# A change to a kernel

A Trainium2 kernel in raw Bass. Each change is traced through the code before it is run; then its result is given, and at the end why.

## The inputs

From the reference program:

~~~python
D_MODEL = 1024
BATCH = 1
SEQ = 1024
DEPTH = 1
CHUNK = 64
HEAD_DIM = 64
A_HEADS = 8
A_KV_HEADS = 2
A_GROUP = A_HEADS // A_KV_HEADS
WINDOW = 128
WINDOW_CHUNKS = WINDOW // CHUNK
BAND = WINDOW_CHUNKS * CHUNK
B_HEADS = 4
B_V_DIM = 2 * HEAD_DIM
Q_BLOCK = 128
A_Q = A_HEADS * HEAD_DIM
A_KV = A_KV_HEADS * HEAD_DIM
B_QK = B_HEADS * 2 * HEAD_DIM
B_V = B_HEADS * B_V_DIM
D_MIX = A_Q + B_V
D_IN = A_Q + 2 * A_KV + 2 * B_QK + B_V
SPLITS = [A_Q, A_Q + A_KV, A_Q + 2 * A_KV, A_Q + 2 * A_KV + B_QK, A_Q + 2 * A_KV + 2 * B_QK]
N_BUCKETS = 32
MAX_DISTANCE = 128
D_FF = 2816
CONV_WIDTH = 3
D_PLE = 256
NEG_INF = -1e30
EPS = 1e-6
kernel_name = 'hybrid_swa_sink_diffattn_convffn_block'
_drawn_inputs = setup_inputs
def setup_inputs(seed: int = 0) -> dict:
    key = jax.random.key(seed)
    ks = jax.random.split(key, 20)
    f32 = jnp.float32
    nrm = lambda k, shp, sc: jax.random.normal(k, shp, f32) * sc
    return {
        'x': nrm(ks[0], (BATCH, SEQ, D_MODEL), 1.0),
        'p': nrm(ks[1], (DEPTH, BATCH, SEQ, D_PLE), 1.0),
        'w_in': nrm(ks[2], (DEPTH, D_MODEL, D_IN), D_MODEL ** -0.5),
        'w_out': nrm(ks[3], (DEPTH, D_MIX, D_MODEL), D_MIX ** -0.5),
        'sinks': nrm(ks[4], (DEPTH, A_HEADS), 0.5),
        'lambda_q': nrm(ks[5], (DEPTH, 2, HEAD_DIM), 0.1),
        'lambda_k': nrm(ks[6], (DEPTH, 2, HEAD_DIM), 0.1),
        'subln_gain': 1.0 + nrm(ks[7], (DEPTH, B_V_DIM), 0.02),
        'rel_bias': nrm(ks[8], (N_BUCKETS, A_HEADS + B_HEADS), 0.5),
        'norm_mix': 1.0 + nrm(ks[9], (DEPTH, D_MODEL), 0.02),
        'norm_ffn': 1.0 + nrm(ks[10], (DEPTH, D_MODEL), 0.02),
        'norm_ple': 1.0 + nrm(ks[11], (DEPTH, D_MODEL), 0.02),
        'w_ffn_in': nrm(ks[12], (DEPTH, D_MODEL, 2 * D_FF), D_MODEL ** -0.5),
        'conv_w': nrm(ks[13], (DEPTH, CONV_WIDTH, D_FF), CONV_WIDTH ** -0.5),
        'conv_b': nrm(ks[14], (DEPTH, D_FF), 0.01),
        'w_ffn_out': nrm(ks[15], (DEPTH, D_FF, D_MODEL), D_FF ** -0.5),
        'w_ple': nrm(ks[16], (DEPTH, D_PLE, D_MODEL), D_PLE ** -0.5),
        'w_ple_gate': nrm(ks[17], (DEPTH, D_MODEL, D_MODEL), D_MODEL ** -0.5),
        'norm_final': 1.0 + nrm(ks[18], (D_MODEL,), 0.02),
    }
def setup_inputs(seed=0):
    import zlib
    import numpy as np
    out = dict(_drawn_inputs(seed))
    spreads = {}
    factors = {'sinks': 64.0,
     'subln_gain': 5.159,
     'norm_mix': 2.819,
     'norm_ffn': 4.352,
     'norm_ple': 64.0,
     'conv_b': 25.338,
     'norm_final': 8.444}
    for name, (base, spread) in spreads.items():
        noise = np.random.default_rng([zlib.crc32(name.encode()), seed]).standard_normal(out[name].shape)
        drawn = base * np.exp(spread * noise) if base else spread * noise
        out[name] = __import__('jax').numpy.asarray(drawn.astype(out[name].dtype))
    for name, factor in factors.items():
        out[name] = (out[name] * factor).astype(out[name].dtype)
    return out
~~~

## The kernel

This version passes the check below. Parts that the changes do not touch are left out, as marked.

~~~python
import math
from contextlib import ExitStack
import numpy as np
import concourse.bass as bass
from concourse import mybir
F32 = mybir.dt.float32
F32R = mybir.dt.float32r
ALU = mybir.AluOpType
ACT = mybir.ActivationFunctionType
AX = mybir.AxisListType
P = 128
D = 1024
SEQ = 1024
KD = D // P
NT = SEQ // P
CHUNK = 64
NCH = SEQ // CHUNK
HD = 64
AH, AKV, BH = 8, 2, 4
# ... lines 20 to 29 left out
HALF = 512
REL0 = 255
NREL = 384
# ... lines 33 to 48 left out
def build(nc, x, p, w_in, w_out, sinks, lambda_q, lambda_k, subln_gain, rel_bias, norm_mix, norm_ffn,
# ... lines 50 to 53 left out
    attn = ExitStack()
    late = ExitStack()
    def sb(stack, name, shape, dt=F32):
        return stack.enter_context(nc.sbuf_tensor(name, shape, dt))
# ... lines 58 to 61 left out
    first = ExitStack()
# ... lines 63 to 65 left out
    ident = sb(ctx, "ident", [P, P])
    cols = sb(ctx, "cols", [P, 4 * NF])
    stat = sb(ctx, "stat", [P, 64])
    ps = ctx.enter_context(nc.psum_tensor("ps", [P, 8, HALF], F32))
    psf = ps[:, :, :].rearrange("p b n -> p (b n)")
# ... lines 71 to 76 left out
    v_b = sb(attn, "v_b", [P, NT, BH, 2 * P], F32R)
    small = sb(attn, "small", [P, 64])
# ... lines 79 to 87 left out
    relb = sb(early, "relb", [NB, AH + BH])
    brow = sb(early, "brow", [AH + BH, NREL])
# ... lines 90 to 97 stand in the diff
    o_sb = sb(attn, "o_sb", [P, 2, P])
# ... lines 99 to 106 stand in the diff
    raws = [wv_raw[:, 0], wv_raw[:, 1], w_raw[:, :, :],
            xs0[:, 1, :].rearrange("p (k n) -> p k n", k=KD), wv_raw[:, 0]]
# ... lines 109 to 126 left out
    def bits(ap):
        return ap.bitcast(F32)
    def wo(k, part):
        if k < 2:
            return act_t[:, part, 2 + k, :]
        at = {4: (0, 1), 5: (2, 3), 6: (4, 5), 2: (11, 12), 3: (13, 14), 7: (10, 15)}[k][part] * D
# ... lines 133 to 219 left out
    S = type("S", (), sems)
    def ring(name, n):
        return [ctx.enter_context(nc.semaphore(f"{name}{k}")) for k in range(n)]
    x_loaded, wv_loaded, p_loaded = ring("x_loaded", 4), ring("wv_loaded", NF // 2), ring("p_loaded", 2)
    raw_loaded = ring("raw_loaded", 3)
    b_stored = ring("b_stored", 2)
# ... lines 226 to 230 left out
    for hh in range(BH):
# ... lines 232 to 235 left out
    FIRST_UNITS = 7
    w_count = np.cumsum([16 * len(t) for t in tiles]).tolist()
# ... lines 238 to 276 stand in the diff
        sl = slice(HALF * half, HALF * (half + 1))
        if j == 0:
            return k_a[:, part, sl]
# ... lines 280 to 300 left out
    def _(sp):
# ... lines 302 to 323 left out
        def load_w(j):
            if j == 0:
                sp.wait_ge(S.wv_lo, 3)
            else:
                sp.wait_ge(S.w_lo, j)
            at = 0
            for c, n in tiles[j]:
                sp.dma_start(w_raw[:, :, at:at + n], w_in_v[:, :, c:c + n]).then_inc(S.w_loaded, 16)
                at += n
# ... lines 333 to 338 left out
        sp.dma_start(bias_rows, bass.AP(brow[:, :].tensor, brow[:, :].offset,
                                        [list(brow[:, :].ap[0]), [0, P], [1, NREL]])).then_inc(S.brow_out, 16)
# ... lines 341 to 348 left out
        for hb in range(BH):
# ... lines 350 to 358 left out
        sp.dma_start(g_sub[:, :], row(subln_gain, P)).then_inc(S.bias_in, 16)
        sp.wait_ge(S.vlo, NT)
        sp.wait_ge(S.vhi, NT)
        sp.dma_start(bits(v_a[HD:P, NT:2 * NT]), bits(v_a[0:HD, 0:NT])).then_inc(S.vshift, 16)
        sp.dma_start(bits(v_a[0:HD, NT + 1:2 * NT]), bits(v_a[HD:P, 0:NT - 1])).then_inc(S.vshift, 16)
        for j in range(3, 6):
            load_w(j)
        for n in range(NA):
            sp.wait_ge(S.a_olo, n + 1)
            sp.dma_start(mix_a[n], bits(mst_a[0:HD])).then_inc(S.a_stored, 16)
# ... lines 369 to 372 left out
        def mix_a_back(kt, done):
            g, st = kt // 2, kt % 2
            for l in range(2):
                for e in range(2):
                    at = P * (2 * g + e)
                    sp.dma_start(bits(act_t[HD * e:HD * e + HD, l, kt, :]).rearrange("d (t q) -> d t q", q=P),
                                 mix_a[st * NT:(st + 1) * NT, :, l, at:at + P].rearrange("t d q -> d t q")
                                 ).then_inc(done, 16)
        def mix_b_back(hh, done):
            for l in range(2):
                sp.dma_start(bits(act_t[:, l, 4 + hh, :]).rearrange("d (i q) -> d i q", q=P),
                             mix_b[hh * NT:(hh + 1) * NT, :, l, :].rearrange("i d q -> d i q")).then_inc(done, 16)
        def residual(t):
            sp.dma_start(h[:, t, :], x[t * P:(t + 1) * P, :]).then_inc(x_again[t], 16)
        def load_wo(j):
            k = WO_ORDER[j]
            if j >= 3:
                sp.wait_ge(S.wo_lo, j - 2)
# ... lines 391 to 422 stand in the diff
                sp.wait_ge(S.s4, f - 1)
                sp.wait_ge(S.s3, f - 1)
            sp.dma_start(w_tile(f, 0).rearrange("p (k n) -> p k n", k=KD), w_fi[:, :, f * P:(f + 1) * P]
# ... lines 426 to 432 left out
        def store_u(f):
# ... lines 434 to 439 left out
            else:
                sp.wait_ge(S.u_st, 112 * q + 16)
                sp.dma_start(u_ops[1, q], u_buf(f)[:, 0:HALF]).then_inc(S.u_st, 16)
                sp.dma_start(u_ops[6, q], u_buf(f)[:, HALF:SEQ]).then_inc(S.u_st, 16)
# ... lines 444 to 451 left out
        sp.wait_ge(S.wo_lo, KD)
# ... lines 453 to 471 left out
        def load_b(n, q):
# ... lines 473 to 475 left out
            half = n % 2 if n <= 2 else n - 3
# ... lines 477 to 549 left out
        sp.wait_ge(b_stored[0], 16 * (VIA_DRAM // 2))
        sp.wait_ge(b_stored[1], 16 * (VIA_DRAM // 2))
    @block.gpsimd
    def _(pool):
        nc.gpsimd.memset(ident[:, :], 0.0).then_inc(S.pool_self, 1)
        nc.gpsimd.memset(stat[:, 63:64], -0.5).then_inc(S.pool_self, 1)
# ... lines 556 to 558 left out
        def power(src, dst, ready, done, n):
            pool.wait_ge(ready, n + 1)
            nc.gpsimd.tensor_tensor(dst, src, stat[:, 63:64], ALU.pow).then_inc(done, 1)
# ... lines 562 to 568 left out
        for n in range(NBS):
            o, st = o_t[:, :], 16 + 3 * (n % 2)
            pool.wait_ge(S.b_part, n + 1)
            if n >= 1:
                pool.wait_ge(S.b_y, n)
            nc.gpsimd.tensor_tensor(o, o_sb[:, 0, :], o_sb[:, 1, :], ALU.add).then_inc(S.b_sum, 1)
            pool.wait_ge(S.b_sq, n + 1)
            link(nc.gpsimd.tensor_scalar(stat[:, st + 1:st + 2], stat[:, st:st + 1], 1.0 / P, EPS, ALU.mult, ALU.add))
            link(nc.gpsimd.tensor_tensor(stat[:, st + 2:st + 3], stat[:, st + 1:st + 2], stat[:, 63:64], ALU.pow))
# ... lines 578 to 586 stand in the diff
            nc.gpsimd.tensor_tensor(dst, a, b, ALU.add).then_inc(done, 1)
        def s1(f):
            w_there(pool, f, 1)
            if f == 0:
                pool.wait_ge(S.oproj, 1)
# ... lines 592 to 667 left out
    def _(act):
        def copy(dst, src, done, scale=1.0):
            nc.scalar.activation(dst, src, ACT.Copy, scale=scale).then_inc(done, 1)
        def square(src, junk, acc, done):
            nc.scalar.activation(junk, src, ACT.Square, accum_out=acc).then_inc(done, 1)
# ... lines 673 to 682 left out
        for t in range(NT + 2):
# ... lines 684 to 706 left out
            if t >= 2:
                u = t - 2
                act.wait_ge(S.vproj, u + 1)
                nc.scalar.activation(v_b[:, u, 0:3, 0:P], ps[:, 4 + u % 2, 0:V_CUT].rearrange("p (h n) -> p h n", h=3),
                                     ACT.Copy)
# ... lines 712 to 718 stand in the diff
        act.wait_ge(S.consts_ready, 1)
        nc.scalar.activation(lamt[:, 2:4], lamt[:, 0:2], ACT.Exp).then_inc(S.act_self, 1)
        for u in range(FIRST_UNITS):
# ... lines 722 to 725 left out
        def after_unit(u):
            if u % 2 == 1 and next_w[0] < NTILE:
# ... lines 728 to 742 stand in the diff
            act.wait_ge(raw_loaded[x % 3], 16 * (x // 3 + 1))
            if x == 0:
                act.wait_ge(S.unit_done, NUNIT)
            if x == 2:
                act.wait_ge(S.b_scores, 2 * (NBS - NT))
            if x == 4:
                act.wait_ge(S.b_scores, 2 * NBS)
            if x == 5:
                act.wait_ge(S.b_pv, NBS)
            copy(wo(WO_ORDER[x], 0), raw[:, x % 3, :], S.wo_hi)
# ... lines 753 to 756 left out
        for n in range(NA + 3):
            o = 32 * (n % 2)
            if n >= 3:
                m = n - 3
                act.wait_ge(S.a_pv, m + 1)
                if m >= 1:
                    act.wait_ge(S.a_stored, 16 * m)
                copy(mst_a[0:HD, 0, :], ps[0:HD, 6 + m % 2, :], S.a_ohi)
# ... lines 765 to 771 stand in the diff
                    k0 = first_key(n, j % 2)
                    ex = e_a(n)[:, P * j + k0:P * (j + 1)]
                    nc.scalar.activation(ex, ex, ACT.Exp, bias=small[:, o + 4 + j:o + 5 + j],
# ... lines 775 to 826 stand in the diff
            elif k < RING:
                act.wait_ge(S.oproj, NT)
# ... lines 829 to 867 left out
        def x_hi(g, j):
# ... lines 869 to 874 left out
            elif g == 3:
                act.wait_ge(x_again[j], 32)
                act.wait_ge(x_again[j + 4], 32)
# ... lines 878 to 884 stand in the diff
                x_hi(1, 0)
# ... lines 886 to 900 left out
        def fill(n, f):
            for k in fills_after(nth[n, f]):
                op_hi(k)
# ... lines 904 to 1010 left out
    def _(dve):
# ... lines 1012 to 1016 left out
        def low(dst, src, hi, done, scale=None):
            if scale is None:
                ins = nc.vector.tensor_tensor(dst, src, hi.bitcast(F32), ALU.subtract)
            else:
                ins = nc.vector.scalar_tensor_tensor(out=dst, in0=src, scalar=scale, in1=hi.bitcast(F32),
                                                     op0=ALU.mult, op1=ALU.subtract)
            if done is not None:
                ins.then_inc(done, 1)
            return ins
        def mean_eps(src, dst, width, done):
            nc.vector.tensor_scalar(dst, src, 1.0 / width, EPS, ALU.mult, ALU.add).then_inc(done, 1)
# ... lines 1028 to 1034 left out
        for t in range(NT + 2):
# ... lines 1036 to 1041 left out
            if t < NT:
                dve.wait_ge(S.pow0, t + 1)
                nc.vector.scalar_tensor_tensor(out=xs0[:, t % 2, :], in0=x_in[:, t % 2, :],
                                               scalar=stat[:, 8 + t:9 + t], in1=g_mix[:, :],
                                               op0=ALU.mult, op1=ALU.mult).then_inc(S.xs0_ready, 1)
# ... lines 1047 to 1067 left out
        for j in range(2):
            nc.vector.tensor_tensor(lqk[:, j], lqk[:, j], lqk[:, 2 + j], ALU.mult).then_inc(S.dve_self, 1)
# ... lines 1070 to 1073 left out
        for e in range(2):
            rows = slice(HD * e, HD * e + HD)
            link(nc.vector.tensor_copy(
                sinkt[rows, 0:4].rearrange("p (s g) -> p s g", s=2),
# ... lines 1078 to 1084 stand in the diff
        split_w(1)
        for u in range(FIRST_UNITS):
# ... lines 1087 to 1099 left out
        for hb in range(BH):
            ins = nc.vector.tensor_scalar(bias_b[:, hb, :], bias_b[:, hb, :], farc[:, hb:hb + 1], -1.0,
                                          ALU.subtract, ALU.mult)
        link(ins)
# ... lines 1104 to 1112 stand in the diff
            link(nc.vector.reciprocal(small[:, o + 12:o + 14], small[:, o + 8:o + 10]))
# ... lines 1114 to 1130 stand in the diff
                nc.vector.tensor_tensor_reduce(
                    out=near, in0=near, in1=bias_b[:, hb, 2 * P - nw:2 * P], scale=1.0,
                    scalar=small[:, o + m:o + m + 1] if w > nw else HIGHEST, op0=ALU.add, op1=ALU.min,
                    accum_out=small[:, o + 2 + m:o + 3 + m]).then_inc(S.b_max, 1)
        def wo_low(x):
            dve.wait_ge(S.wo_hi, x + 1)
            low(wo(WO_ORDER[x], 1), raw[:, x % 3, :], wo(WO_ORDER[x], 0), S.wo_lo)
        def c_add(c):
            sl = slice(HALF * (c % 2), HALF * (c % 2 + 1))
            dve.wait_ge(x_again[c // 2], 16)
            dve.wait_ge(S.c_done, c + 1)
            nc.vector.tensor_tensor(h[:, c // 2, sl], ps[:, c_bank(c), :], h[:, c // 2, sl], ALU.add).then_inc(S.c_added, 1)
# ... lines 1143 to 1146 left out
        for n in range(NA + 3):
            if n < NA:
# ... lines 1149 to 1151 left out
                if n >= 3:
                    dve.wait_ge(S.a_turned, n - 2)
                for j in range(4):
                    g, c = j // 2, j % 2
                    k0 = first_key(n, c)
# ... lines 1157 to 1168 left out
                nc.vector.tensor_tensor(dif, neg, sink[0], ALU.add).then_inc(S.a_logits, 1)
            if n >= 3:
                m = n - 3
                dve.wait_ge(S.a_ohi, m + 1)
                low(mst_a[0:HD, 1, :], ps[0:HD, 6 + m % 2, :], mst_a[0:HD, 0, :], S.a_olo)
# ... lines 1174 to 1180 stand in the diff
                dve.wait_ge(S.a_exp, m + 1)
                link(nc.vector.tensor_tensor(small[:, o + 20:o + 24], small[:, o + 12:o + 16], small[:, o + 16:o + 20],
                                             ALU.add))
                link(nc.vector.reciprocal(small[:, o + 24:o + 28], small[:, o + 20:o + 24]))
                ex = e_a(m).rearrange("p (j k) -> p j k", j=4)
                nc.vector.tensor_tensor(ex, ex, small[:, o + 24:o + 28].unsqueeze(2).to_broadcast([P, 4, P]),
                                        ALU.mult).then_inc(S.a_probs, 1)
# ... lines 1188 to 1221 stand in the diff
            dve.wait_ge(S.s1, f + 1)
            w_there(dve, f, 0)
# ... lines 1224 to 1246 left out
        def x_lo(g, j):
# ... lines 1248 to 1250 left out
            if g <= 2:
                sl = slice((j + 4 * (g - 1)) * P, (j + 4 * (g - 1) + 1) * P)
                low(act_t[:, 1, :, sl], src.rearrange("p b (k n) -> p (b k) n", k=4), act_t[:, 0, :, sl], S.xlo1)
            elif g == 3:
                dst = hx[:, :, :].rearrange("p (u j) n -> p u j n", u=2)[:, :, j, :]
# ... lines 1256 to 1262 stand in the diff
            t, j, b = O_TILE[i], i // 2, 2 * (i % 2)
            if i == 2:
# ... lines 1265 to 1270 left out
            dve.wait_ge(S.oproj, i + 1)
            nc.vector.tensor_tensor(h[:, t, :], ps[:, b:b + 2, :].rearrange("p b n -> p (b n)"), h[:, t, :],
                                    ALU.add).then_inc(S.h_mid, 1)
# ... lines 1274 to 1276 left out
            nc.vector.scalar_tensor_tensor(out=xs[:, i % 2, :], in0=h[:, t, :], scalar=stat[:, 8 + i:9 + i],
                                           in1=g_ffn[:, :], op0=ALU.mult, op1=ALU.mult).then_inc(S.xs1_ready, 1)
# ... lines 1279 to 1291 left out
        def fill(n, f):
            for k in fills_after(nth[n, f]):
                op_lo(k)
        def c11(f):
# ... lines 1296 to 1299 left out
            nc.vector.tensor_tensor(a_buf[:, 2:2 + HALF], ps[:, bank_of[2], :], p1_buf, ALU.add).then_inc(S.c11, 1)
        def u2(f):
            pos(6, f)
            dve.wait_ge(S.p1_out, f + 1)
            nc.vector.tensor_tensor(u2_buf, ps[:, bank_of[6], :], p1_buf, ALU.add).then_inc(S.u2, 1)
# ... lines 1305 to 1451 left out
        for t in range(NT + 1):
            if t >= 1:
# ... lines 1454 to 1456 left out
                nc.vector.tensor_tensor(conv[:, :], ps[:, 5:7, :].rearrange("p b n -> p (b n)"), conv[:, :],
                                        ALU.mult).then_inc(S.gated, 1)
                dve.wait_ge(S.gated, m + 1)
                nc.vector.tensor_tensor(h[:, m, :], conv[:, :], h[:, m, :], ALU.add).then_inc(S.h_new, 1)
# ... lines 1461 to 1464 left out
            if t >= 1:
# ... lines 1466 to 1470 left out
                nc.vector.scalar_tensor_tensor(out=gel[:, :], in0=h[:, m, :], scalar=stat[:, 44 + m:45 + m],
                                               in1=g_fin, op0=ALU.mult, op1=ALU.mult).then_inc(S.o_ready, 1)
    @block.tensor
    def _(pe):
        def mm(dst, lhs, rhs, start, stop):
            return nc.tensor.matmul(dst, lhs, rhs, start=start, stop=stop)
        pe.wait_ge(S.ident_ready, 1)
        pe.wait_ge(S.cols_in, 32)
        nc.tensor.transpose(ps[:, 7, 0:4 * NF], prow[0:4 * NF, :], ident[0:4 * NF, 0:4 * NF]).then_inc(S.cols_t, 1)
        pe.wait_ge(S.onehot_in, 32)
        mm(ps[0:AH + BH, 6, 0:NREL], relb[:, :], oneh[:, :], True, True).then_inc(S.brow_t, 1)
# ... lines 1482 to 1486 left out
        for t in range(NT + 1):
# ... lines 1488 to 1492 left out
            if t >= 1:
# ... lines 1494 to 1501 left out
                for k in range(KD):
                    for n, (a, b) in enumerate(SPLIT3):
                        st, en = k == 0 and n == 0, k == KD - 1 and n == 2
                        lhs = act_t[:, a, k, u * P:(u + 1) * P]
# ... lines 1506 to 1514 stand in the diff
                if u < FIRST_UNITS:
                    if u >= 2:
# ... lines 1517 to 1539 stand in the diff
                             wo(k, b)[:, HALF * half:HALF * (half + 1)], k == 0 and n == 0, k == C_ROWS - 1 and n == 2)
            ins.then_inc(S.c_done, 1)
        def a_out(m, g, c):
            return ps[0:HD, 6 + m % 2, 2 * P * g:2 * P * (g + 1)].rearrange("d (e c q) -> d e c q", e=2, c=2)[:, :, c, :]
        for u in range(FIRST_UNITS):
            unit(u)
# ... lines 1546 to 1568 stand in the diff
                s, t = n // NT, n % NT
                if n >= 2:
# ... lines 1571 to 1573 left out
                for c in range(2):
                    ch = 2 * t + c
                    k0 = first_key(n, c)
# ... lines 1577 to 1583 left out
            if n >= 3:
                m = n - 3
                pe.wait_ge(S.a_tlo, m + 1)
                if m >= 2:
                    pe.wait_ge(S.a_olo, m - 1)
                if m == 0:
                    pe.wait_ge(S.vshift, 32)
                for g in range(2):
                    for c in range(2):
                        at = P * (2 * g + c)
                        if first_key(m, c):
                            kr, vt = slice(HD, P), NT
                        else:
# ... lines 1597 to 1603 stand in the diff
                pe.wait_ge(S.a_probs, m + 1)
                if m >= 1:
                    pe.wait_ge(S.a_tlo, m)
                for j in range(4):
# ... lines 1608 to 1654 stand in the diff
                if i == 0:
                    pe.wait_ge(S.wo_lo, WO_ORDER.index(k) + 1)
                    if k == 2:
                        pe.wait_ge(S.mix_23, 16 * 8)
                for n, (a, b) in enumerate(SPLIT3):
                    for half in range(2):
                        ins = mm(ps[:, 2 * (i % 2) + half, :], act_t[:, a, k, t * P:(t + 1) * P],
                                 wo(k, b)[:, HALF * half:HALF * (half + 1)],
# ... lines 1663 to 1668 stand in the diff
            return ins
        def x_turn(g, j):
# ... lines 1671 to 1680 left out
            elif g == 3:
                pe.wait_ge(S.t3_tok, j + 1)
                turn4(t_tmp[2], b)
# ... lines 1684 to 1693 stand in the diff
            oproj(i, O_ROWS[:1])
            if i == 2:
# ... lines 1696 to 1851 left out
def kernel(**inputs):
# ... lines 1853 to 1856 left out
    for name in _INS:
# ... lines 1858 to 1860 left out
        elif name not in ('rel_bias', 'norm_final'):
            a = a[0]
        arrays[f"in_{name}"] = np.ascontiguousarray(a)
        args.append(nc.dram_tensor(f"in_{name}", a.shape, F32, kind="ExternalInput").ap())
    oh = bucket_one_hot()
    arrays["in_onehot"] = oh
    args.append(nc.dram_tensor("in_onehot", oh.shape, F32, kind="ExternalInput").ap())
    args.append(nc.dram_tensor("out_0", (SEQ, D), F32, kind="ExternalOutput").ap())
    args.append(nc.dram_tensor("bias_rows", (AH + BH, P, NREL), F32).ap())
    args.append(nc.dram_tensor("mix_a", (2 * NT, HD, 2, HALF), F32).ap())
    args.append(nc.dram_tensor("mix_b", (BH * NT, P, 2, P), F32).ap())
# ... lines 1872 to 1874 left out
~~~

## The check

Each version is built for the chip and then run in the instruction-level simulator with its race detector on. The run must end, and the outputs must be finite and agree with the reference within bounds. A version can fail by a data race, a semaphore race, a deadlock, NaN or inf, wrong values, a read of memory that it has not written, or a refusal by the build. The simulator fills memory that was never written with NaN and refuses most reads of bytes that still belong to an earlier tile. The race detector takes semaphore waits and drains, with what follows from them, as order. Queue order serves between TensorE's matmuls and transposes, except in the row-tile case below; on another engine it does not order a compute instruction's write after an earlier compute instruction's read, whatever the distance. It also counts as data races, when nothing orders them, two engines on one PSUM bank and 32-partition quadrant, reads included; two matmuls from different row tiles of one tiling mode into one bank and quadrant; and two Pool instructions in which different Q7 cores both read or both write the same 16 partitions, the cores being counted from each operand's start partition. A wait on an engine's compute instruction covers its earlier compute instructions. Most reads of SBUF or PSUM bytes last written under another tensor's name are refused, padding included.

## Change 1, to the kernel above

~~~diff
--- before.py
+++ after.py
@@ -90,8 +90,13 @@
     lqk = sb(early, "lqk", [P, 4, HD])
     sink_row = sb(early, "sink_row", [P, AH])
     early.close()
-    e_t = sb(attn, "e_t", [P, 2, 2, SEQ])
-    a_t = sb(attn, "a_t", [P, 2, SEQ], F32R)
+    e_l = sb(attn, "e_l", [P, 2, SEQ])
+    e_s = sb(attn, "e_s", [P, 2, HALF])
+    other_a = ExitStack()
+    a_f = sb(other_a, "a_f", [P, 2, SEQ])
+    other_a.close()
+    a_l = sb(attn, "a_l", [P, 2, SEQ], F32R)
+    a_s = sb(attn, "a_s", [P, 2, HALF], F32R)
     bias_b = sb(attn, "bias_b", [P, BH, 2 * P])
     bias_a = sb(attn, "bias_a", [P, 2, 2, P])
     g_sub = sb(attn, "g_sub", [P, P])
@@ -99,8 +104,8 @@
     o_t = sb(attn, "o_t", [P, P])
     mst = sb(attn, "mst", [P, 2, 2, P], F32R)
     attn.close()
-    mst_a = a_t[:, :, HALF:2 * HALF]
-    y_t = [bias_a[:, 0, 0, :], bias_a[:, 0, 1, :]]
+    mst_a = a_s
+    y_t = [bias_a[:, 0, 0, :], bias_a[:, 0, 1, :], bias_a[:, 1, 1, :]]
     sq_out = bias_a[:, 1, 0, :]
     wv = wq[:, 2 * D:12 * D].rearrange("p (l k n) -> p l k n", l=2, k=KD)
     V_CUT = 3 * P
@@ -238,39 +243,58 @@
     NA, NBS = 2 * NT, BH * NT
     HALVES = 2 * (NUNIT - FIRST_UNITS)
     def a_fill(n):
-        return n if n < NA + 2 else None
-    def b_fill(n):
-        return NA + 2 + n if n < HALVES - NA - 2 else None
-    def turned_with(n):
-        if n % NT == 0:
-            return ()
-        ms = (n - 5, n - 4) if n % NT == 1 else (n - 4,)
-        return tuple(m for m in ms if 0 <= m < NBS)
-    def y_bank(n, m):
-        at = 5 * HALF + P * ((n - 1) % NT + 1 if n <= NBS else 0) + P * (m - turned_with(n)[0])
+        return n if n < NA + 3 else None
+    UNITS = [0, 1, 2, 3, 4, 5, 6, 7, 8, 9, 10, 11, 12, 13, 14, 15, 16, 17, 19, 18, 20, 21, 23, 22, 24, 25]
+    B_FILL = dict(zip((1, 2, 3, 5, 6, 7, 8, 9, 10, 11, 12, 13, 14, 15, 16, 17, 18, 19, 20), range(NA + 3, HALVES)))
+    BLOCKS = (7, 0, 6, 1, 5, 2, 4, 3)
+    def blk(n):
+        return n // NT, BLOCKS[n % NT]
+    def width(n):
+        return P * (BLOCKS[n % NT] + 1)
+    def sc_at(n, m):
+        i = BLOCKS[n % NT]
+        if n % 2 == 0:
+            return HALF + m * (2 * HALF if i >= 6 else width(n))
+        return 5 * HALF + m * width(n) if i <= 1 else HALF * (4 + m)
+    def one_bank(n):
+        return BLOCKS[n % NT] in (0, 1, 4, 5)
+    def pieces(at, w):
+        cuts = [0] + [x * HALF - at for x in range(1, 8) if 0 < x * HALF - at < w] + [w]
+        return list(zip(cuts[:-1], cuts[1:]))
+    def e_b(n, m):
+        return (e_s if n % 2 else e_l)[:, m, 0:width(n)]
+    def a_b(n):
+        return a_s if n % 2 else a_l
+    T_AT = 6 * HALF
+    yt = []
+    for k in range(NBS):
+        i = BLOCKS[k % NT]
+        room = min(2, (7 if k % 2 == 0 else 3) - i)
+        m0 = sum(len(v) for v in yt)
+        yt.append(tuple(range(m0, max(m0, min(m0 + room, k - 2)))))
+    m0 = sum(len(v) for v in yt)
+    yt += [tuple(range(m0, NBS - 2)), (NBS - 2,), (NBS - 1,)]
+    def y_bank(k, m):
+        at = T_AT + width(k) if k < NBS else HALF * (4, 5, 6)[k - NBS]
+        at += P * (m - yt[k][0])
         return psf[:, at:at + P]
     C_ROWS = 2
-    C_FROM = 22
+    C_FROM = 24
     VIA_DRAM = 2 * NT
     def c_units(n):
-        if n < C_FROM:
-            return ()
-        if n < NBS:
-            return (n - C_FROM,)
-        first = NBS - C_FROM + 2 * (n - NBS)
-        return tuple(c for c in (first, first + 1) if c < 2 * NT)
+        return (2 * (n - C_FROM), 2 * (n - C_FROM) + 1) if C_FROM <= n < NBS else ()
     def c_bank(c):
-        return c % 2 if c > NBS - C_FROM else 0
+        return 0
     O_ROWS = (4, 5, 6, 2, 3, 7)
     WO_ORDER = (0, 1) + O_ROWS
-    WO_SPLITS = {20: (0,), 21: (1,), 25: (2,), 26: (3,), NBS: (4,), NBS + 2: (5,), NBS + 3: (6,)}
+    WO_SPLITS = {21: (0,), 22: (1,), 23: (2,), 25: (3,), NBS - 1: (4,), NBS + 1: (5,), NBS + 2: (6,), NBS + 3: (7,)}
     def mix_dst(m, part):
-        hh, i = m // NT, m % NT
+        hh, i = blk(m)
         if m < VIA_DRAM:
             return mst[:, m % 2, part, 0:P]
         return act_t[:, part, 4 + hh, i * P:(i + 1) * P]
     def e_a(n):
-        return e_t[:, n % 3 // 2, n % 3 % 2, HALF:2 * HALF]
+        return a_f[:, 0, HALF:SEQ] if n % 3 == 2 else e_s[:, n % 3, :]
     def first_key(n, c):
         return HD if n % NT == 0 and c == 0 else 0
     def tile_dst(j, half, part):
@@ -391,32 +415,36 @@
             sp.dma_start(raw[:, j % 3, :], w_out[k * P:(k + 1) * P, :]).then_inc(raw_loaded[j % 3], 16)
         for n in range(VIA_DRAM):
             sp.wait_ge(S.b_ylo, n + 1)
-            sp.dma_start(mix_b[n], bits(mst[:, n % 2])).then_inc(b_stored[n % 2], 16)
-            if n in (0, 4):
-                load_w(11 + n // 4)
+            sp.dma_start(mix_b[blk(n)[0] * NT + blk(n)[1]], bits(mst[:, n % 2])).then_inc(b_stored[n % 2], 16)
+            if n in (0, 5):
+                load_w(11 + n // 5)
             if n == 10:
                 sp.wait_ge(S.a_pv, NA)
                 sp.wait_ge(S.a_stored, 16 * NA)
                 for j in range(3):
                     load_wo(j)
+                for t in range(3):
+                    residual(t)
         sp.wait_ge(S.unit_done, NUNIT)
         mix_a_back(0, S.mix_c)
         mix_a_back(1, S.mix_c)
         sp.wait_ge(S.w_lo, NTILE)
-        residual(0)
-        residual(1)
+        for t in range(3, 5):
+            residual(t)
+        load_wo(3)
+        for t in range(5, NT):
+            residual(t)
+        load_wo(4)
         sp.wait_ge(b_stored[0], 16 * (VIA_DRAM // 2))
         sp.wait_ge(b_stored[1], 16 * (VIA_DRAM // 2))
         mix_b_back(0, S.mix_45)
         mix_b_back(1, S.mix_45)
-        for t in range(2, NT):
-            residual(t)
-        for j in range(3, KD):
-            load_wo(j)
-            if j == 5:
-                sp.wait_ge(S.c_done, 2 * NT)
-                mix_a_back(2, S.mix_23)
-                mix_a_back(3, S.mix_23)
+        load_wo(5)
+        load_wo(6)
+        sp.wait_ge(S.c_done, 2 * NT)
+        mix_a_back(2, S.mix_23)
+        mix_a_back(3, S.mix_23)
+        load_wo(7)
         sp.dma_start(g_ffn[:, :], row(norm_ffn, D)).then_inc(S.gffn_in, 16)
         def load_a(f):
             if f >= 2:
@@ -578,9 +606,9 @@
             if n == 0:
                 pool.wait_ge(S.consts_scaled, 1)
             link(nc.gpsimd.tensor_scalar(o, o, stat[:, st + 2:st + 3], None, ALU.mult))
-            if n >= 2:
-                pool.wait_ge(S.b_yturned, n - 1)
-            nc.gpsimd.tensor_tensor(y_t[n % 2], o, g_sub[:, :], ALU.mult).then_inc(S.b_y, 1)
+            if n >= 3:
+                pool.wait_ge(S.b_yturned, n - 2)
+            nc.gpsimd.tensor_tensor(y_t[n % 3], o, g_sub[:, :], ALU.mult).then_inc(S.b_y, 1)
         def minus(dst, a, b, done):
             nc.gpsimd.tensor_tensor(dst, a, b, ALU.subtract).then_inc(done, 1)
         def plus(dst, a, b, done):
@@ -712,7 +740,7 @@
                 nc.scalar.activation(v_b[:, u, 3, 0:P], ps[:, 6 + u % 2, 0:P], ACT.Copy)
                 copy(v_a[:, u, 0, :], ps[:, 6 + u % 2, P:2 * P], S.vhi)
         def unit_hi(u):
-            j, half = u // 2, u % 2
+            j, half = UNITS[u] // 2, UNITS[u] % 2
             act.wait_ge(S.unit_done, u + 1)
             copy(tile_dst(j, half, 0), unit_src(u), S.unit_hi, unit_scale(j) or 1.0)
         split_w(1)
@@ -728,15 +756,16 @@
                 split_w(next_w[0])
                 next_w[0] += 1
         def b_exps(n):
-            pr, w = n % 2, P * (n % NT + 1)
-            o = 32 + 16 * pr
+            o = 32 + 16 * (n % 2)
+            if n == 1:
+                act.wait_ge(S.a_turned, NA)
             if n >= 2:
                 act.wait_ge(S.b_diff, n - 1)
                 act.wait_ge(S.b_turned, n - 1)
             for m in range(2):
-                at = HALF * (1 + 2 * m)
-                act.wait_ge(S.b_max, 2 * n + m + 1)
-                nc.scalar.activation(e_t[:, pr, m, 0:w], psf[:, at:at + w], ACT.Exp, scale=-1.0,
+                at = sc_at(n, m)
+                act.wait_ge(S.b_max, 2 * n + (2 if one_bank(n) else m + 1))
+                nc.scalar.activation(e_b(n, m), psf[:, at:at + width(n)], ACT.Exp, scale=-1.0,
                                      bias=small[:, o + 2 + m:o + 3 + m],
                                      accum_out=small[:, o + 8 + m:o + 9 + m]).then_inc(S.b_exp, 1)
         def wo_hi(x):
@@ -765,7 +794,7 @@
             if 2 <= n <= NA + 1:
                 m = n - 2
                 act.wait_ge(S.a_turned, m + 1)
-                copy(a_t[:, 0, 0:HALF], ps[:, 5, :], S.a_thi)
+                copy(a_l[:, 0, 0:HALF], ps[:, 5, :], S.a_thi)
             if n < NA:
                 act.wait_ge(S.a_logits, n + 1)
                 for j in range(4):
@@ -775,52 +804,56 @@
                                          accum_out=small[:, o + 12 + j:o + 13 + j])
                 nc.scalar.activation(small[:, o + 16:o + 20], small[:, o + 8:o + 12], ACT.Exp).then_inc(S.a_exp, 1)
             fill_hi(a_fill(n))
-            if NA <= n < NA + 2:
-                b_exps(n - NA)
+            if n == NA:
+                b_exps(0)
         def pending_w(n):
-            part = b_fill(n - 1) if n >= 1 else None
+            part = B_FILL.get(n - 1)
             if part is not None and part % 2 == 1:
                 after_unit(FIRST_UNITS + part // 2)
-        for n in range(NBS + 5):
-            if 2 <= n <= NBS + 1:
-                act.wait_ge(S.b_turned, n - 1)
-            for m in turned_with(n - 1):
-                act.wait_ge(S.b_yturned, turned_with(n - 1)[-1] + 1)
+        def o_square(m):
+            act.wait_ge(S.b_sum, m + 1)
+            square(o_t[:, :], sq_out, stat[:, 16 + 3 * (m % 2):17 + 3 * (m % 2)], S.b_sq)
+        def y_his(k):
+            for m in yt[k]:
+                act.wait_ge(S.b_yturned, yt[k][-1] + 1)
                 if 2 <= m < VIA_DRAM:
                     act.wait_ge(b_stored[m % 2], 16 * (m // 2))
                 if m == VIA_DRAM:
                     act.wait_ge(S.unit_done, NUNIT)
-                copy(mix_dst(m, 0), y_bank(n - 1, m), S.b_yhi)
+                copy(mix_dst(m, 0), y_bank(k, m), S.b_yhi)
+        for n in range(1, NBS + 5):
             if 2 <= n <= NBS + 1:
                 m = n - 2
-                w = P * (m % NT + 1)
                 act.wait_ge(S.b_turned, m + 1)
-                if m >= 1:
-                    act.wait_ge(S.b_pv, m)
-                if m == 4:
+                if m >= 2:
+                    act.wait_ge(S.b_pv, m - 1)
+                if m == 0:
+                    act.wait_ge(S.a_pv, NA)
+                if m == 1:
                     act.wait_ge(S.a_stored, 16 * NA)
-                copy(a_t[:, 0, 0:w], psf[:, 5 * HALF:5 * HALF + w], S.b_thi)
+                copy(a_b(m)[:, 0, 0:width(m)], psf[:, T_AT:T_AT + width(m)], S.b_thi)
+                y_his(m)
+            if n < NBS:
+                b_exps(n)
+            pending_w(n)
+            part = B_FILL.get(n)
+            if part is not None and part % 2 == 1:
+                unit_hi(FIRST_UNITS + part // 2)
             if 3 <= n <= NBS + 2:
-                m = n - 3
+                o_square(n - 3)
+            if 2 <= n <= NBS + 1:
+                m = n - 2
                 act.wait_ge(S.b_pv, m + 1)
                 if m >= 1:
-                    act.wait_ge(S.b_sq, m)
+                    act.wait_ge(S.b_sum, m)
                 act.wait_ge(S.b_diff, m + 1)
                 col = 32 + 16 * (m % 2) + 12
                 nc.scalar.activation(o_sb[:, :, :], ps[:, 7, 0:2 * P].rearrange("p (a q) -> p a q", a=2), ACT.Copy,
                                      scale=small[:, col:col + 1]).then_inc(S.b_part, 1)
-            pending_w(n)
-            if 2 <= n < NBS:
-                b_exps(n)
-            part = b_fill(n)
-            if part is not None and part % 2 == 1:
-                unit_hi(FIRST_UNITS + part // 2)
-            if 3 <= n <= NBS + 2:
-                m = n - 3
-                act.wait_ge(S.b_sum, m + 1)
-                square(o_t[:, :], sq_out, stat[:, 16 + 3 * (m % 2):17 + 3 * (m % 2)], S.b_sq)
             for x in WO_SPLITS.get(n, ()):
                 wo_hi(x)
+            if n >= NBS + 2:
+                y_his(n - 2)
         def op_hi(k):
             if k < 2:
                 act.wait_ge(S.oproj, 1)
@@ -878,7 +911,6 @@
                 copy(hx[:, :, 0:HALF].rearrange("p (u j) n -> p u j n", u=2)[:, :, j, :], src, S.xhi1)
             else:
                 copy(t4x[:, j, 0:HALF], ps[:, b, :], S.xhi1)
-        wo_hi(KD - 1)
         for i in range(NT):
             j = i // 2
             if i == 2:
@@ -1078,7 +1110,7 @@
                 sink_row[rows, :].rearrange("p (g s e) -> p s g e", g=2, s=2)[:, :, :, e]))
         nc.vector.tensor_scalar(sinkt[:, 4:8], sinkt[:, 0:4], -1.0, None, ALU.mult).then_inc(S.consts_ready, 1)
         def unit_lo(u):
-            j, half = u // 2, u % 2
+            j, half = UNITS[u] // 2, UNITS[u] % 2
             dve.wait_ge(S.unit_hi, u + 1)
             low(tile_dst(j, half, 1), unit_src(u), tile_dst(j, half, 0), S.unit_lo,
                 unit_scale(j))
@@ -1104,9 +1136,7 @@
         nc.vector.memset(bias_b[0:HD, :, P + HD:2 * P], MASKED).then_inc(S.consts_scaled, 1)
         dve.wait_ge(S.consts_scaled, 1)
         def b_diffs(m):
-            q = m % 2
-            w = P * (m % NT + 1)
-            o = 32 + 16 * q
+            o = 32 + 16 * (m % 2)
             dve.wait_ge(S.b_exp, 2 * m + 2)
             if m >= 2:
                 dve.wait_ge(S.b_part, m - 1)
@@ -1114,17 +1144,15 @@
             link(nc.vector.scalar_tensor_tensor(out=small[:, o + 14:o + 15], in0=small[:, o + 13:o + 14],
                                                 scalar=lamt[:, 5:6], in1=small[:, o + 8:o + 9], op0=ALU.mult,
                                                 op1=ALU.mult))
-            nc.vector.scalar_tensor_tensor(out=e_t[:, q, 0, 0:w], in0=e_t[:, q, 1, 0:w],
-                                           scalar=small[:, o + 14:o + 15], in1=e_t[:, q, 0, 0:w],
-                                           op0=ALU.mult, op1=ALU.add).then_inc(S.b_diff, 1)
+            nc.vector.scalar_tensor_tensor(out=e_b(m, 0), in0=e_b(m, 1), scalar=small[:, o + 14:o + 15],
+                                           in1=e_b(m, 0), op0=ALU.mult, op1=ALU.add).then_inc(S.b_diff, 1)
         def b_logits(n):
-            hb, i, pr = n // NT, n % NT, n % 2
-            w = P * (i + 1)
+            hb, w = n // NT, width(n)
             nw = min(w, 2 * P)
-            o = 32 + 16 * pr
+            o = 32 + 16 * (n % 2)
             for m in range(2):
-                at = HALF * (1 + 2 * m)
-                dve.wait_ge(S.b_scores, 2 * n + m + 1)
+                at = sc_at(n, m)
+                dve.wait_ge(S.b_scores, 2 * n + (2 if one_bank(n) else m + 1))
                 if w > nw:
                     link(nc.vector.tensor_reduce(small[:, o + m:o + m + 1], psf[:, at:at + w - nw], axis=AX.X, op=ALU.min))
                 near = psf[:, at + w - nw:at + w]
@@ -1174,7 +1202,7 @@
             if 2 <= n <= NA + 1:
                 m = n - 2
                 dve.wait_ge(S.a_thi, m + 1)
-                low(a_t[:, 1, 0:HALF], ps[:, 5, :], a_t[:, 0, 0:HALF], S.a_tlo)
+                low(a_l[:, 1, 0:HALF], ps[:, 5, :], a_l[:, 0, 0:HALF], S.a_tlo)
             if 1 <= n <= NA:
                 m = n - 1
                 o = 32 * (m % 2)
@@ -1188,34 +1216,37 @@
             fill_lo(a_fill(n))
             if n == NA:
                 b_logits(0)
-            if n == NA + 1:
-                b_diffs(0)
-                b_logits(1)
         def pending_w(n):
-            part = b_fill(n - 1) if n >= 1 else None
+            part = B_FILL.get(n - 1)
             if part is not None and part % 2 == 1:
                 after_unit(FIRST_UNITS + part // 2)
-        for n in range(NBS + 5):
-            if 2 <= n <= NBS:
-                b_diffs(n - 1)
+        def y_los(k):
+            for m in yt[k]:
+                dve.wait_ge(S.b_yhi, yt[k][-1] + 1)
+                low(mix_dst(m, 1), y_bank(k, m), mix_dst(m, 0), S.b_ylo)
+        for n in range(1, NBS + 5):
+            if n < NBS:
+                b_logits(n)
+            cs = c_units(n)
+            if cs:
+                c_add(cs[0])
             if 2 <= n <= NBS + 1:
                 m = n - 2
-                w = P * (m % NT + 1)
                 dve.wait_ge(S.b_thi, m + 1)
-                low(a_t[:, 1, 0:w], psf[:, 5 * HALF:5 * HALF + w], a_t[:, 0, 0:w], S.b_tlo)
-            for m in turned_with(n - 1):
-                dve.wait_ge(S.b_yhi, turned_with(n - 1)[-1] + 1)
-                low(mix_dst(m, 1), y_bank(n - 1, m), mix_dst(m, 0), S.b_ylo)
-            if 2 <= n < NBS:
-                b_logits(n)
+                low(a_b(m)[:, 1, 0:width(m)], psf[:, T_AT:T_AT + width(m)], a_b(m)[:, 0, 0:width(m)], S.b_tlo)
+                y_los(m)
+            if n <= NBS:
+                b_diffs(n - 1)
             pending_w(n)
-            part = b_fill(n)
+            part = B_FILL.get(n)
             if part is not None and part % 2 == 1:
                 unit_lo(FIRST_UNITS + part // 2)
-            for c in c_units(n):
-                c_add(c)
+            if cs:
+                c_add(cs[1])
             for x in WO_SPLITS.get(n, ()):
                 wo_low(x)
+            if n >= NBS + 2:
+                y_los(n - 2)
         def minus(dst, a, b):
             return nc.vector.tensor_tensor(dst, a, b, ALU.subtract)
         def s2(f):
@@ -1256,7 +1287,6 @@
                 low(dst[:, :, HALF:D], src, dst[:, :, 0:HALF], S.xlo1)
             else:
                 low(t4x[:, j, HALF:D], ps[:, b, :], t4x[:, j, 0:HALF], S.xlo1)
-        wo_low(KD - 1)
         dve.wait_ge(S.gffn_in, 16)
         nc.vector.memset(a_buf[:, 0:2], 0.0).then_inc(S.pad_zero, 1)
         for i in range(NT):
@@ -1506,9 +1536,9 @@
                         mm(ps[:, 4 + u % 2, 0:V_CUT], lhs, wv[:, b, k, 0:V_CUT], st, en)
                         ins = mm(ps[:, 6 + u % 2, 0:2 * P], lhs, wv[:, b, k, V_CUT:], st, en)
                 ins.then_inc(S.vproj, 1)
-        def unit(u, part=None):
-            j, half = u // 2, u % 2
-            if part != 1:
+        def unit(u, ks=range(KD)):
+            j, half = UNITS[u] // 2, UNITS[u] % 2
+            if ks[0] == 0:
                 pe.wait_ge(S.w_lo, j + 1)
                 if u == 0:
                     pe.wait_ge(S.xlo0, NT)
@@ -1517,23 +1547,24 @@
                         pe.wait_ge(S.unit_lo, u - 1)
                 else:
                     pe.wait_ge(S.unit_lo, u)
-            for k in range(KD) if part is None else range(KD // 2 * part, KD // 2 * (part + 1)):
+            for k in ks:
                 for n, (a, b) in enumerate(SPLIT3):
                     ins = mm(ps[:, unit_bank(u), :], w_sl[:, j % 2, a, k, :],
                              act_t[:, b, k, HALF * half:HALF * (half + 1)],
                              k == 0 and n == 0, k == KD - 1 and n == 2)
-            if part != 0:
+            if ks[-1] == KD - 1:
                 ins.then_inc(S.unit_done, 1)
+        def fill(part, quarters=(0, 1)):
+            k0 = KD // 2 * (part % 2) + 2 * quarters[0]
+            unit(FIRST_UNITS + part // 2, range(k0, k0 + 2 * len(quarters)))
         def c_unit(c):
             t, half = c // 2, c % 2
             if c == 0:
                 pe.wait_ge(S.wo_lo, C_ROWS)
                 pe.wait_ge(S.mix_c, 16 * 4 * C_ROWS)
                 pe.wait_ge(S.unit_lo, NUNIT)
-            elif c == NBS - C_FROM + 1:
-                pe.wait_ge(S.b_exp, 2 * NBS)
             else:
-                pe.wait_ge(S.c_added, c - 1 if c_bank(c - 1) != c_bank(c) else c)
+                pe.wait_ge(S.c_added, c)
             for k in range(C_ROWS):
                 for n, (a, b) in enumerate(SPLIT3):
                     ins = mm(ps[:, c_bank(c), :], act_t[:, a, k, t * P:(t + 1) * P],
@@ -1546,23 +1577,33 @@
         pe.wait_ge(S.vlo, NT)
         pe.wait_ge(S.unit_lo, 6)
         def b_score(n):
-            hb, i = n // NT, n % NT
-            w = P * (i + 1)
+            hb, i = blk(n)
+            w = width(n)
             if n == 0:
                 pe.wait_ge(S.a_logits, NA)
-            if i == 0:
+            if n == 1:
+                pe.wait_ge(S.a_tlo, NA)
+            if n % NT == 0:
                 pe.wait_ge(S.unit_lo, 14 + 4 * hb)
-            if n >= 1:
-                pe.wait_ge(S.b_exp, 2 * n)
-            for kc in range(0, w, HALF):
-                ke = min(w, kc + HALF)
+            if n >= 2:
+                pe.wait_ge(S.b_exp, 2 * n if n % NT == 0 else 2 * n - 2)
+            part = [[(m, kc, ke) for kc, ke in pieces(sc_at(n, m), w)] for m in range(2)]
+            if i <= 1:
+                groups = [part[0], part[1]]
+            elif i in (4, 5):
+                groups = [[part[0][0], part[1][1]], [part[0][1]], [part[1][0]]]
+            else:
+                groups = [list(x) for x in zip(*part)]
+            for x, group in enumerate(groups):
+                if len(group) == 1 and x == len(groups) - 1:
+                    pe.wait_ge(S.b_scores, 2 * n + 1)
                 for z, (a, b) in enumerate(SPLIT3):
-                    for m in range(2):
+                    for m, kc, ke in group:
                         rows = slice(HD * m, HD * m + HD)
-                        at = HALF * (1 + 2 * m)
+                        at = sc_at(n, m)
                         ins = mm(psf[:, at + kc:at + ke], qk[rows, hb % 2, 0, a, i * P:(i + 1) * P],
                                  qk[rows, hb % 2, 1, b, kc:ke], z == 0, z == 2)
-                        if ke == w and z == 2:
+                        if z == 2 and (x == len(groups) - 1 or len(groups[-1]) == 1 and x == len(groups) - 2):
                             ins.then_inc(S.b_scores, 1)
         for n in range(NA + 3):
             if n < NA:
@@ -1597,7 +1638,7 @@
                             kr, vt = slice(0, P), (m % NT if c else NT + m % NT)
                         for z, (a, b) in enumerate(SPLIT3):
                             ins = mm(a_out(m, g, c), v_a[kr, vt, a, HD * g:HD * g + HD],
-                                     a_t[kr, b, at:at + P], z == 0, z == 2)
+                                     a_l[kr, b, at:at + P], z == 0, z == 2)
                 ins.then_inc(S.a_pv, 1)
             if 2 <= n <= NA + 1:
                 m = n - 2
@@ -1608,47 +1649,57 @@
                     ins = nc.tensor.transpose(ps[:, 5, P * j:P * (j + 1)], e_a(m)[:, P * j:P * (j + 1)],
                                               ident[:, :])
                 ins.then_inc(S.a_turned, 1)
-            if NA <= n < NA + 2:
-                b_score(n - NA)
+            if n == NA:
+                b_score(0)
             if a_fill(n) is not None:
-                unit(FIRST_UNITS + a_fill(n) // 2, a_fill(n) % 2)
-        for n in range(NBS + 4):
-            if 2 <= n < NBS:
-                b_score(n)
-            if b_fill(n) is not None:
-                unit(FIRST_UNITS + b_fill(n) // 2, b_fill(n) % 2)
-            for c in c_units(n):
-                c_unit(c)
-            if 2 <= n <= NBS + 1:
-                pe.wait_ge(S.b_tlo, n - 1)
-            for y in turned_with(n - 1):
-                pe.wait_ge(S.b_ylo, y + 1)
-            for y in turned_with(n):
-                pe.wait_ge(S.b_y, y + 1)
-                nc.tensor.transpose(y_bank(n, y), y_t[y % 2], ident[:, :]).then_inc(S.b_yturned, 1)
-            if 1 <= n <= NBS:
-                m = n - 1
-                nk = m % NT + 1
-                pe.wait_ge(S.b_diff, m + 1)
-                for k in range(nk):
-                    ins = nc.tensor.transpose(psf[:, 5 * HALF + k * P:5 * HALF + (k + 1) * P],
-                                              e_t[:, m % 2, 0, k * P:(k + 1) * P], ident[:, :])
-                ins.then_inc(S.b_turned, 1)
-            if 2 <= n <= NBS + 1:
-                m = n - 2
-                hb, nk = m // NT, m % NT + 1
-                if m == 0:
-                    pe.wait_ge(S.a_olo, NA)
-                pe.wait_ge(S.b_tlo, m + 1)
-                if m >= 1:
-                    pe.wait_ge(S.b_part, m)
-                for k in range(nk):
-                    mm(ps[:, 7, 0:2 * P], a_t[:, 0, k * P:(k + 1) * P], v_b[:, k, hb, :], k == 0, False)
-                    ins = mm(ps[:, 7, 0:P], a_t[:, 1, k * P:(k + 1) * P], v_b[:, k, hb, 0:P], False, k == nk - 1)
-                ins.then_inc(S.b_pv, 1)
-        pe.wait_ge(S.c_added, 2 * NT)
-        pe.wait_ge(S.b_ylo, NBS)
-        pe.wait_ge(S.mix_45, 16 * 4)
+                fill(a_fill(n))
+        b_score(1)
+        def y_turn(k):
+            for m in yt[k]:
+                pe.wait_ge(S.b_y, m + 1)
+                nc.tensor.transpose(y_bank(k, m), y_t[m % 3], ident[:, :]).then_inc(S.b_yturned, 1)
+        def b_turn(k):
+            nk = width(k) // P
+            pe.wait_ge(S.b_diff, k + 1)
+            if k == 0:
+                pe.wait_ge(S.a_olo, NA)
+            else:
+                pe.wait_ge(S.b_tlo, k)
+                if yt[k - 1]:
+                    pe.wait_ge(S.b_ylo, yt[k - 1][-1] + 1)
+                if k % 2 == 0:
+                    pe.wait_ge(S.b_part, k)
+            y_turn(k)
+            for c in range(nk):
+                ins = nc.tensor.transpose(psf[:, T_AT + c * P:T_AT + (c + 1) * P], e_b(k, 0)[:, c * P:(c + 1) * P],
+                                          ident[:, :])
+            ins.then_inc(S.b_turned, 1)
+        def b_value(m):
+            hb, nk = m // NT, width(m) // P
+            pe.wait_ge(S.b_tlo, m + 1)
+            if yt[m]:
+                pe.wait_ge(S.b_ylo, yt[m][-1] + 1)
+            if m >= 1:
+                pe.wait_ge(S.b_part, m)
+            for k in range(nk):
+                mm(ps[:, 7, 0:2 * P], a_b(m)[:, 0, k * P:(k + 1) * P], v_b[:, k, hb, :], k == 0, False)
+                ins = mm(ps[:, 7, 0:P], a_b(m)[:, 1, k * P:(k + 1) * P], v_b[:, k, hb, 0:P], False, k == nk - 1)
+            ins.then_inc(S.b_pv, 1)
+        for n in range(1, NBS):
+            if n + 1 < NBS:
+                b_score(n + 1)
+            part, cs = B_FILL.get(n), c_units(n)
+            if part is not None:
+                fill(part, (0,) if n % 2 else (0, 1))
+            if cs:
+                c_unit(cs[0])
+            if n >= 2:
+                b_value(n - 2)
+            if part is not None and n % 2:
+                fill(part, (1,))
+            if cs:
+                c_unit(cs[1])
+            b_turn(n - 1)
         def oproj(i, rows):
             t = O_TILE[i]
             for k in rows:
@@ -1663,6 +1714,24 @@
                                  k == O_ROWS[0] and n == 0, k == O_ROWS[-1] and n == 2)
             if rows[-1] == O_ROWS[-1]:
                 ins.then_inc(S.oproj, 1)
+        b_value(NBS - 2)
+        b_turn(NBS - 1)
+        pe.wait_ge(S.c_added, 2 * NT)
+        pe.wait_ge(S.mix_45, 16 * 4)
+        oproj(0, O_ROWS[:2])
+        b_value(NBS - 1)
+        oproj(1, O_ROWS[:2])
+        y_turn(NBS)
+        pe.wait_ge(S.b_ylo, 3 * NT)
+        oproj(0, O_ROWS[2:3])
+        oproj(1, O_ROWS[2:3])
+        y_turn(NBS + 1)
+        oproj(0, O_ROWS[3:5])
+        y_turn(NBS + 2)
+        oproj(1, O_ROWS[3:5])
+        pe.wait_ge(S.b_ylo, NBS)
+        oproj(0, O_ROWS[5:])
+        oproj(1, O_ROWS[5:])
         def turn4(src, bank):
             for k in range(4):
                 ins = nc.tensor.transpose(ps[:, bank, k * P:(k + 1) * P], src[:, k * P:(k + 1) * P], ident[:, :])
@@ -1684,10 +1753,6 @@
                 turn4(t_tmp[3], b + 1).then_inc(S.tr1, 1)
             else:
                 turn4(t_tmp[4], b).then_inc(S.tr1, 1)
-        oproj(0, O_ROWS[:3])
-        oproj(1, O_ROWS[:3])
-        oproj(0, O_ROWS[3:])
-        oproj(1, O_ROWS[3:])
         for i in range(2, NT):
             j = i // 2
             pe.wait_ge(S.h_mid, i - 1)
~~~

### Trace

1. Hunks in order.
- Buffers: `e_t` and `a_t` become `e_l`, `e_s`, `a_l`, `a_s`, with `a_f` closed so that it shares bytes with `a_l`. `mst_a` is `a_s`, and `y_t` has three slots.
- Schedule helpers: `UNITS`, `B_FILL`, `BLOCKS`, `sc_at`, `T_AT`, `yt`, `y_bank`, `c_bank`, `WO_SPLITS`, `blk`, `e_a`.
- Sync queue: order of `residual`, `load_wo`, `mix_a_back`, `mix_b_back`.
- Pool: the `y_t` ring and its `b_yturned` wait.
- Scalar: `b_exps`, `b_thi`, `y_his`, `b_part`, `o_square`, `wo_hi`.
- Vector: `b_logits`, `b_diffs`, `b_tlo`, `y_los`, `c_add`, `wo_low`.
- Tensor: `unit`/`fill`, `c_unit`, `b_score`, `y_turn`, `b_turn`, `b_value`, and an `oproj` tail.

2. Space. Before: `e_t` 16 KiB + `a_t` 8 KiB = 24 KiB. After: 8 + 4 + 8 + 4 = 24 KiB, since `a_f` is closed before `a_l`. There is no growth.

3. Names. Does a read cross from `a_f` to `a_l`? `e_a` uses only `a_f[:, 0, HALF:SEQ]`, while stage A uses `a_l[:, :, 0:HALF]`, which is disjoint. The first wide write to `a_l` is `b_thi` for m=0, after `act.wait_ge(S.a_pv, NA)`. That wait covers the earlier transposes of `a_f`. Later reads of `a_l` follow its own writes. `e_s` is rewritten by `b_exps(1)` after `a_turned` 16, and `a_s` at m=1 after `a_stored` 16*16. These close. The places of early buffers beneath them, and of `h` and `raw`, are left out.

4. Fill counts. `UNITS` has 26 entries, so HALVES = 38. Stage A runs parts 0..18. `B_FILL` has 19 keys for parts 19..37: n=1 is 19, n=6 is 23, n=20 is 37. Odd n run k quarters 0 and 1 separately, and each half unit still gets four k values. `unit_done` comes at k=7. C units: n=24..31, two each, 16 in all.

5. Score banks. Even turns: block 7 takes banks 1-2 and 3-4; block 6 the same; block 5 runs 512..2048; block 4 runs 512..1792. Odd turns: blocks 0 and 1 sit in bank 5, blocks 2 and 3 in banks 4 and 5. Can turn 8 (banks 1-4) meet turn 7 (banks 4-5)? `2 * n if n % NT == 0` waits for `b_exp` 16, which covers turn 7. Turn 2 uses bank 4 while turn 1 is in bank 5. Turn 5 waits `b_exp` 8, so turn 3 is read out. This closes.

6. Row tiles. m=0 reads rows 0-63 and m=1 rows 64-127. Block 4 pieces: m=0 is 0:512 (bank 1) and 512:640 (bank 2); m=1 at 1152 is 0:384 (bank 2) and 384:640 (bank 3). The two bank-2 groups are separated by `pe.wait_ge(S.b_scores, 2 * n + 1)`, and the preceding group increments. Blocks 0 and 1 are separated likewise. In blocks 2, 3, 6 and 7 the paired pieces lie in different banks. In shared-bank turns the Vector and Scalar sides wait for both maps through `one_bank`. This closes.

7. Table `yt`. k=0,1,2 are empty; k=3 gives (0,), k=4 (1,), k=5 (2,), k=6 (3,), k=7,8 nothing, k=9 (4,5), k=10 (6,), k=11 (7,8). The pattern repeats to k=30 (27,). The tail is (28,29), (30,), (31,), so all 32 appear once.

8. Could the Pool ring stall across k=7,8? y(7) needs `b_yturned` 5, met at k=9. `y_turn(9)` needs y(5), which needs only 3 turned. `b_part` for m=9 needs `b_sum` 9, hence y(7), but comes after `b_turn(9)`. No cycle. At k=11, y(8) needs `o_square(8)` at Scalar n=11, before tensor n=12. This closes.

9. Turn area and bank 7. `b_turn(k)` writes from 3072. Even k reaches bank 7 and waits `b_part` k; that is produced after `b_value(k-1)`, issued just before it. `b_value(m)` waits `b_tlo` m+1, the `b_ylo` of `yt[m]`, and `b_part` m. The tensor side is ordered against all readers.

10. Are the readers ordered against each other? Take k=3, block 1, width 256. T(3) is at 3072..3328 in bank 6. `y_bank(3, 0)` is 3072 + 256 = 3328..3456, also bank 6, on all 128 partitions.
Scalar, n=5: `copy(a_b(m)[:, 0, 0:width(m)], psf[:, T_AT:T_AT + width(m)], S.b_thi)` and then `y_his(m)`, which waits `b_yturned` 1 and runs `copy(mix_dst(m, 0), y_bank(k, m), S.b_yhi)`.
Vector, n=5: `dve.wait_ge(S.b_thi, m + 1)`, that is 4, then `low(...)` reading T(3) in bank 6.
`b_thi` 4 therefore releases the Vector read of bank 6 while Scalar goes on to its own bank-6 read.

11. Does another wait order this pair? `b_yturned` 1 comes from `y_turn(3)`, which precedes the transposes of T(3), so it cannot imply the later `b_tlo` 4. For m=0 neither the `b_stored` nor the `unit_done` wait applies. No `b_tlo` wait stands between `b_thi` and the y copy. In the other direction, `b_tlo` waits only `b_thi`, which comes before the y copy. `y_los` waits `b_yhi`, but only after `low` on T has been issued. The pair is open both ways.

12. Was it open before? The removed Scalar order copied y first and T second, so the `b_thi` wait also covered the y read. The change reversed that order.

13. Does a repeat separate them by bank? k=4: T is 3072..3840 and y(1) is 3840..3968, so both touch bank 7. k=5: T is 3072..3456 and y(2) is 3456..3584, bank 6. At k=4 the Vector read spans banks 6 and 7, so overlap remains. The Trainium skill's PSUM page states that Scalar and Vector reads of one bank and quadrant collide even on disjoint columns, and that the bank must be guarded rather than the address.

14. Remaining places. `b_stored` for (7,8) concerns different parities. m=16 waits for `unit_done` and is reached at n=21, after part 37. `wo_hi(5)` waits `b_pv` 32; `b_value(31)` comes after only `O_ROWS[:2]`, which need `wo_lo` 4, given at n=25. `load_wo(5)` and `load_wo(6)` need `wo_lo` 3 and 4. `mix_a_back(2)` follows `c_done` 16. No cycle is visible. The tail y areas are in banks 4, 5 and 6, whose scores and T are done.

15. Weighing: semaphore counts and score banks hold. The fault met first is at k=3: the Scalar read of y(0) and the Vector read of T(3) in bank 6 have no order on any schedule. A data race report is forecast.

Verdict before the run: it fails with a data race (chance of passing: 6 in 100).

### Result

The version failed with a data race.

~~~text
PsumBankConflict: PSUM bank conflict (core 0): DVE READ(ps) and the earlier Activation READ(ps) both use PSUM bank 6, partitions 0-31, and nothing orders them: the earlier instruction is Activation instruction #209 and engine DVE is only synchronized with Activation instructions through #208.
Prior Instruction I-2135 : ACT Activation wait:S[b_yturned]>=1 out=[dt.float32r@mst_set:[[512, 128], [1, 128]]] in=[dt.float32@ps_set+3328:[[4096, 128], [1, 128]], 0, 1, 0] func=ActivationFunctionType.Copy  update:S[b_yhi]++1
Current Instruction I-4556 : DVE TensorTensor wait:S[b_thi]>=4 out=[dt.float32r@a_s_set+512:[[1024, 128], [1, 256]]] in=[dt.float32@ps_set+3072:[[4096, 128], [1, 256]], dt.float32@a_s_set:[[1024, 128], [1, 256]]] op=AluOpType.subtract  update:S[b_tlo]++1
  Fi
~~~

## Trying a fix

Steps 10 to 12 found this. Activation #209 (I-2135) reads y(0) at `ps_set+3328`; DVE I-4556 reads T(3) at +3072, released by `b_thi` 4, which covers only through #208. The repair restores the removed order: y before T, still behind `b_turned`, for every k.

~~~diff
--- before.py
+++ after.py
@@ -832,6 +832,6 @@
                 if m == 1:
                     act.wait_ge(S.a_stored, 16 * NA)
+                y_his(m)
                 copy(a_b(m)[:, 0, 0:width(m)], psf[:, T_AT:T_AT + width(m)], S.b_thi)
-                y_his(m)
             if n < NBS:
                 b_exps(n)
~~~

`b_thi` m+1 will cover the y reads, and the Vector `low` on y follows both Scalar reads. `b_turned` still keeps the Tensor writes away. `b_thi` now also waits for `b_stored` or `unit_done`, but `y_los` already stood behind those in the same Vector step and the Tensor side needs `b_ylo` too, so no new cycle appears. Counts and space stay. The remaining risk is a second fault, likely in left-out buffer placements under `h` or `raw`. Chance of passing: 77 in 100.

The patched version failed with a data race.

~~~text
RaceCondition: Single-core race (core 0)
WRITE(g_ffn) without proper synchronization with prior op READ(e_s) which is PE instruction #2355, but this WRITE is only synchronized with PE instructions through #2338. The current op is SDMA packets on HWDGE queue of SP (qSPDynamicHW) engines 0,1,2,3,4,5,6,7,8,9,10,11,12,13,14,15 (#125 on engine 0).
Prior Instruction I-9751 :  PE Matmult wait:S[b_ylo]>=28 out=[dt.float32@ps_set+3072:[[4096, 128], [1, 128]]] in=[dt.float32@ident_set:[[128, 128], [1, 128]], dt.float32@e_s_set:[[1024, 128], [1, 128]]] start_tensor_calc=True stop_tensor_calc=True is_transpose=True tile_size=(128, 128) tile_position=(0, 0) 
[cut]
~~~

### A second try, on top of the first

The run passes the bank-6 conflict, so the first cause and patch held there; another fault that it hid now shows. The SP load of `g_ffn` writes bytes of `e_s`. The prior operation is PE #2355, I-9751, a transpose of `e_s` to `ps_set+3072` under `b_ylo` 28: `b_turn(31)`, since `yt[30]` is (27,). SP knows PE only through #2338. Before the load, `load_wo(7)` waits `wo_lo` 5. Change 1 moved split 4 from `NBS` to `NBS - 1`, so this count comes before Vector has waited for anything after `b_turn(31)`. Likewise `wo_low(7)` now precedes the last two `y_los`, so the later `sp.wait_ge(S.wo_lo, KD)` no longer covers attention's end. One repair is to supply that end. `b_ylo` `NBS` before the load does so for both. The message is cut.

~~~diff
--- before.py
+++ after.py
@@ -446,4 +446,5 @@
         mix_a_back(3, S.mix_23)
         load_wo(7)
+        sp.wait_ge(S.b_ylo, NBS)
         sp.dma_start(g_ffn[:, :], row(norm_ffn, D)).then_inc(S.gffn_in, 16)
         def load_a(f):
~~~

`b_ylo` 32 follows the last `b_yhi`, hence `b_yturned` 32, hence `b_turn(31)` and `b_value(31)`. What it needs, `mix_45`, `mix_23`, the residuals and all eight `load_wo`, is issued earlier on SP, and Vector waits `gffn_in` only after its loop, so no cycle forms. Counts and space stay. The risk left is another hidden race in buffers whose places are left out, or on a queue other than SP. Chance of passing: 70 in 100.

The patched version passed the check.

The run confirms both mends for the check; the patched version was not run on a chip. The wait adds more order than the reported pair needs: `b_turned` `NBS` orders that pair. `b_ylo` also keeps the `g_ffn` load from overlapping `b_value(31)` and the last y turns. "so this count comes before" is wrong: split 4 at `NBS` stood behind no `b_turn(31)` either. The later loads' hazard rests on left-out placements, unproven.

## Why change 1 failed

One PSUM bank and quadrant, reads included, decides the first fault. The check states the rule, and the Trainium skill's PSUM page measures Scalar read against Vector read as a collision even at disjoint columns, with error 1004 and mostly wrong data. A chip would be harmed whenever the two reads overlap in time; not run. Before the change, the loop over `turned_with(n - 1)` preceded the `b_thi` copy.

The second fault: a DMA may overwrite bytes only behind their last reader. SP waits `c_done` 16 before `load_wo(7)`. The old `c_units` gave units 14 and 15 at n=34, after the last score transposes at n=32, so that wait covered them. The new one issues unit 15 at n=31. From its last matmul the Tensor queue holds one y transpose, five for T(30), ten matmuls of `b_value(30)` and then the first of `b_turn(31)`: 17 instructions, which is #2338 to #2355.

The trace in hindsight. The forecast was right. Step 10 decided the first fault; steps 11 and 12 closed the other waits and named the old order that protected the pair.

Step 14 is incomplete where it says `b_value(31)` comes "after only `O_ROWS[:2]`, which need `wo_lo` 4". Of the output products only `oproj(0, O_ROWS[:2])` precedes it, since `oproj(1, O_ROWS[:2])` follows it, and the second of the two rows is 5, index 3, so `wo_lo` 4 is right. The waits for `S.c_added` 16 and `S.mix_45` 64 also stand before it, and the step does not name them there.

The same step looked for cycles behind `c_done` 16 and did not ask which Tensor reads that count still covers once the C units end at n=31. Step 3 set aside the places of the early buffers, `h` and `raw`, whose lines are left out. The place of `g_ffn` over `e_s` shows in the second run's message. The patched version settles the rest for the check only, together with its added `S.b_ylo` wait.

To carry over. When copies out of PSUM are reordered on one engine, work out the bank and quadrants of each, and check that every copy which shares a bank and quadrant with another engine's access is still ordered against it by some wait, in either direction, reads against reads included. When work that a DMA waits for moves earlier, recheck which later readers of the overwritten bytes that wait covered.
